# Two-layer trunk mixing S5 scans, gated linear attention and feed-forward blocks

A Trainium2 kernel in Tile, and a series of changes to it. Each change is traced through the code, then its result is given.

The kernel runs two layers, each a `mix` block (S5 scan, gated linear attention, GLU) followed by `ffn`, with the residual kept in `xT`. Weights are streamed through `Weights` as high and low `F32R` halves, and `dense` accumulates three products per block in a PSUM tile. Activations share one `act` tag with `NACT` slots of `[P, L]`, and PSUM is split into four `mm` and four `aux` tiles. The `manual_schedule` blocks fix the issue order of PE, Activation and SP, and of DVE in some regions; tracked dependencies and slot releases order the rest. In layer 0, `bg0` weaves the generators `prep_small`, `prep_v`, `prep_rot` and the one that builds `Wk` between the matmul blocks, as the letters of `TABLES` say.

## The inputs

The reference program's inputs, by name, type and shape:

~~~text
x: float32 [1, 512, 1024]
norm_mix: float32 [2, 1024]
w_in: float32 [2, 1024, 2064]
s5_lam_re: float32 [2, 32, 64]
s5_lam_im: float32 [2, 32, 64]
s5_b_re: float32 [2, 32, 64, 16]
s5_b_im: float32 [2, 32, 64, 16]
s5_c_re: float32 [2, 32, 16, 64]
s5_c_im: float32 [2, 32, 16, 64]
s5_d: float32 [2, 512]
s5_log_step: float32 [2, 32]
s5_w_glu: float32 [2, 512, 512]
s5_b_glu: float32 [2, 512]
s5_out_norm: float32 [2, 512]
gla_w_gate: float32 [2, 16, 256]
gla_b_gate: float32 [2, 256]
gla_out_norm: float32 [2, 512]
w_out: float32 [2, 1024, 1024]
norm_ffn: float32 [2, 1024]
w_ffn_in: float32 [2, 1024, 5632]
w_ffn_out: float32 [2, 2816, 1024]
norm_final: float32 [1024]
~~~

## The kernel

This version passes the check below. Parts that the changes do not touch are left out, as marked.

~~~python
import math
from contextlib import ExitStack
import numpy as np
import concourse.bass as bass
import concourse.tile as tile
from concourse import mybir
from concourse._compat import with_exitstack
F32 = mybir.dt.float32
F32R = mybir.dt.float32r
U32 = mybir.dt.uint32
AF = mybir.ActivationFunctionType
ALU = mybir.AluOpType
P = 128
L = 512
DM = 1024
KD = DM // P
DEPTH = 2
D_IN = 2064
DFF = 2816
NFF = DFF // P
EPS = 1e-6
NCH = 8
TS = 4
CS = 16
NB = 4
UB = 8
WARM = 9
AUXG = (1, 2)
NFULL = KD - 2
HL = L // 2
halfs = (slice(0, HL), slice(HL, L))
FIN_ORDER = (1, 0, 2, 3)
FIN_POOL = ((1, 0),)
FIN_SOLO = ((1, 1),)
FIN_ACT = ((1, 3),)
GLU_MID = 1
NORM_AT = 3
RF_AT = 4
POOL_W = (17,)
FF_PARTS = (3, 4, 5, 5, 5)
O_Q, O_K, O_V, O_G, O_R = 512, 768, 1024, 1536, 2048
SMALL = {}
# ... lines 43 to 49 left out
NSMALL = _off
NHEAD = SMALL["wgate"][0]
NROT = 16 + P // 16
CONST = {}
# ... lines 54 to 57 left out
NCONST = _off
NCST = NCONST - NROT
# ... lines 60 to 73 left out
TAIL = [("glu", n) for n in range(4)] + [("s5", n) for n in range(KD)] + [("gla", n) for n in range(KD)]
# ... lines 75 to 102 left out
ORDER = block_order()
BIDX = {b: i for i, b in enumerate(ORDER)}
NUNIT = len(ORDER) // UB
assert NUNIT * UB == len(ORDER) == len(BIDX)
class Weights:
    LOOK = 2
# ... lines 109 to 112 left out
    def load(self, upto):
        while self.next_raw <= min(upto, DEPTH * NUNIT - 1):
            u = self.next_raw
            t = self.pool.tile([P, UB * P], F32, tag="raw", name=f"raw{u}", bufs=2)
# ... lines 117 to 119 left out
    def head(self):
        raw = self.raw.pop(0)
        hi = self.pool.tile([P, UB * P], F32R, tag="whi", name="whi0", bufs=3)
        lo = self.pool.tile([P, UB * P], F32R, tag="wlo", name="wlo0", bufs=3)
        self.split[0] = (hi, lo)
        self.next_split = 1
        for a, b in ((0, 2), (2, 8)):
            s = slice(a * P, b * P)
            self.nc.scalar.copy(hi[:, s], raw[:, s])
            self.nc.vector.tensor_tensor(lo[:, s], raw[:, s], hi[:, s].bitcast(F32), op=ALU.subtract)
            yield
    def ensure(self, u):
        while self.next_split <= min(u + self.LOOK, DEPTH * NUNIT - 1):
# ... lines 133 to 135 left out
            hi = self.pool.tile([P, UB * P], F32R, tag="whi", name=f"whi{v}", bufs=3)
            lo = self.pool.tile([P, UB * P], F32R, tag="wlo", name=f"wlo{v}", bufs=3)
# ... lines 138 to 146 left out
    def get(self, l, blk, width=1):
# ... lines 148 to 150 left out
        self.ensure(u)
        self.at = l * NUNIT * UB + b + width - 1
        hi, lo = self.split[u]
        return hi[:, s:s + width * P], lo[:, s:s + width * P]
@with_exitstack
def tile_trunk(
    ctx: ExitStack,
    tc: tile.TileContext,
    xt: bass.AP,
    wst: bass.AP,
    wr: bass.AP,
    small: bass.AP,
    s5l: bass.AP,
    s5bc: bass.AP,
    const: bass.AP,
    out: bass.AP,
):
    nc = tc.nc
    PS = bass.MemoryType.PSUM
    cp = ctx.enter_context(tc.tile_pool(name="cp", bufs=1))
    wp = ctx.enter_context(tc.tile_pool(name="wp", bufs=1))
    ap = ctx.enter_context(tc.tile_pool(name="ap", bufs=1))
    pp = ctx.enter_context(tc.tile_pool(name="pp", bufs=1, space=PS))
    NACT = 41
    def act(name, dt=F32, shape=(P, L)):
        return ap.tile(list(shape), dt, tag="act", name=name, bufs=NACT)
    def psum(name, tag="mm"):
        return pp.tile([P, L], F32, tag=tag, name=name, bufs=4)
    W = Weights(tc, wp, wst)
    xall = cp.tile([P, NHEAD + KD * L], F32, name="xall")
    xT = [xall[:, NHEAD + k * L:NHEAD + (k + 1) * L] for k in range(KD)]
    cst = cp.tile([P, NCST], F32, name="cst")
    sml = [cp.tile([P, NSMALL], F32, name=f"sml{l}") for l in range(DEPTH)]
    lam = cp.tile([P, 3, DEPTH, 16], F32, name="lam")
    cidx_t = cp.tile([P, NROT], F32, name="cidx_t")
    ones_r = cp.tile([P, P], F32R, name="ones")
    ones = ones_r.bitcast(F32)
    bias = cp.tile([P, 4], F32, name="bias")
# ... lines 189 to 194 left out
    GELU = "gelu_apprx_tanh_and_others"
    LNEXP, SILU = "natural_log_exp_and_others", "silu_and_others"
    def startup():
        table(LNEXP)
        raw0 = wp.tile([P, UB * P], F32, tag="raw", name="raw0", bufs=2)
# ... lines 200 to 217 left out
        nc.vector.memset(ones, 1.0)
        warm = psum("warm", "aux")
        for _ in range(WARM):
            nc.tensor.matmul(warm[:, 0:P], ones, ones, start=True, stop=True)
        nc.vector.memset(bias[:, 0:1], EPS)
        nc.vector.memset(bias[:, 1:2], 1.0)
        nc.vector.memset(bias[:, 2:3], math.pi / 2)
    def C(n):
        a, b = CONST[n]
        return cst[:, a:b]
    def S(l, n):
        a, b = SMALL[n]
        if l == 0 and b <= NHEAD:
            return xall[:, a:b]
        return sml[l][:, a:b]
    Wk = cp.tile([P, 2, 16, P], F32, name="Wk")
    Vx = cp.tile([P, 16, 2, TS + 1, 2, 16], F32, name="Vx")
    Tz = cp.tile([P, 16, P], F32, name="Tz")
    qz = [[cp.tile([P, 4, 2, 64], F32, name=f"qz{hp}{i}") for i in range(2)] for hp in range(2)]
    cosT = cp.tile([P, 16, P], F32, name="cosT")
    sinT = cp.tile([P, 16, P], F32, name="sinT")
    M, A, SB = ALU.mult, ALU.add, ALU.subtract
    RND = 1.5 * 2.0 ** 23
    NS = DEPTH * 16
    sp = {}
    def prep_small():
        v = nc.vector
        def st(n):
            sp[n] = cp.tile([P, NS], F32, name=f"sp_{n}")
            return sp[n]
# ... lines 248 to 253 left out
        def tt(o, a, b, op):
            v.tensor_tensor(o, a, b, op=op)
# ... lines 256 to 261 left out
        nc.scalar.activation(mag, dl, AF.Exp)
        nc.scalar.activation(mag4, dl, AF.Exp, scale=float(TS))
        kk, r0, ab, sn, cs = tm(), tm(), tm(), tm(), tm()
        v.tensor_scalar(kk, th, 1.0 / (2 * math.pi), RND, op0=M, op1=A)
# ... lines 266 to 272 left out
        PIF = 3.1415925
        v.tensor_scalar(r0, r0, PIF, -PIF, op0=ALU.min, op1=ALU.max)
        rho, rk, rhi, rlo = tm(), tm(), st("rhi"), st("rlo")
        v.tensor_scalar(rho, r0, TS / (2 * math.pi), None, op0=M)
        v.tensor_scalar(rk, rho, RND, -RND, op0=A, op1=A)
        tt(rho, rho, rk, SB)
        v.tensor_scalar(rhi, rho, 192.0, -192.0, op0=A, op1=A)
        tt(rlo, rho, rhi, SB)
        yield
        table(SILU)
        nc.scalar.activation(ab, r0, AF.Abs)
        nc.scalar.activation(sn, r0, AF.Sin)
        nc.scalar.activation(cs, ab, AF.Sin, scale=-1.0, bias=b_hpi)
        table(LNEXP)
        ar, ai = st("a1r"), st("a1i")
        tt(ar, mag, cs, M)
        tt(ai, mag, sn, M)
        yield
        am, t1, t2, t3, t4 = kk, step, dl, ab, r0
        fr, fi = st("fr"), st("fi")
        v.tensor_scalar(am, ar, -1.0, None, op0=A)
        tt(t1, am, lr, M)
        tt(t2, ai, li, M)
        tt(t1, t1, t2, A)
        tt(t3, ai, lr, M)
        tt(t4, am, li, M)
        tt(t3, t3, t4, SB)
# ... lines 300 to 302 left out
        v.reciprocal(t2, t2)
        tt(fr, t1, t2, M)
        tt(fi, t3, t2, M)
        def cmul(n, x, y):
            r, i = st(f"a{n}r"), st(f"a{n}i")
            xr, xi, yr, yi = sp[f"a{x}r"], sp[f"a{x}i"], sp[f"a{y}r"], sp[f"a{y}i"]
            tt(r, xr, yr, M)
            tt(t1, xi, yi, M)
            tt(r, r, t1, SB)
            tt(i, xr, yi, M)
            tt(t1, xi, yr, M)
            tt(i, i, t1, A)
        yield
        cmul(2, 1, 1)
        yield
        cmul(3, 2, 1)
        yield
        cmul(4, 2, 2)
    def bcast(a, shape, axis):
        return a.unsqueeze(axis).to_broadcast(list(shape))
    def spv(n, l):
        return sp[n][:, 16 * l:16 * l + 16]
    g3 = [P, 16, 16]
    def v3(t, i=0):
        return t[:, 256 * i:256 * i + 256].rearrange("p (a b) -> p a b", a=16)
    def v4(t):
        return t.rearrange("p (a b) -> p a b", a=4)
    def prep_load(l, blks=None):
        bcs = []
        for i in range(2):
            t = act(f"bc{l}{i}")
            nc.sync.dma_start(t, s5bc[l][:, 512 * i:512 * i + 512])
            bcs.append(t)
        idd = act(f"idd{l}")[:, 0:P]
        nc.sync.dma_start(idd, s5bc[l][:, 4 * 256:])
        return bcs, blks or zeros(f"bk{l}"), idd
    def zeros(name):
        r = []
        for i in range(2):
            t = act(f"{name}{i}")
            nc.gpsimd.memset(t, 0.0)
            r.append(t)
        return r
    def blk4(t):
        return t.rearrange("p (a b c) -> p a b c", a=16, b=2)
    def cplx(e, l, xr, xi, yr, yi, dst_r, dst_i, conj=False):
        ta, tb = act(f"pt{l}"), act(f"pt{l}")
        u = [v3(ta, 0), v3(ta, 1), v3(tb, 0), v3(tb, 1)]
        e.tensor_tensor(u[0], xr, bcast(yr, g3, 2), op=M)
        e.tensor_tensor(u[1], xi, bcast(yi, g3, 2), op=M)
        e.tensor_tensor(u[2], xr, bcast(yi, g3, 2), op=M)
        e.tensor_tensor(u[3], xi, bcast(yr, g3, 2), op=M)
        for o, a, b in dst_r(u[0], u[1]):
            e.tensor_tensor(o, a, b, op=A if conj else SB)
        for o, a, b in dst_i(u[2], u[3]):
            if conj:
                e.tensor_tensor(o, b, a, op=SB)
            else:
                e.tensor_tensor(o, a, b, op=A)
    def halves(t):
        def f(a, b):
            return [
                (t[64 * g:64 * g + 64, :, g, :], a[64 * g:64 * g + 64], b[64 * g:64 * g + 64])
                for g in range(2)
            ]
        return f
    def prep_w(l, e, pl):
        bcs, bk, _ = pl
        bb = act(f"bb{l}")
# ... lines 372 to 383 left out
        def place(part, d, tr):
            for q in range(4):
                nc.sync.dma_start(
                    Wk[32 * d:32 * d + 32, part, :, 32 * q:32 * q + 32],
                    tr[32 * q:32 * q + 32].rearrange("p (a r) -> p a r", a=16),
                )
        def flat(t):
            return t.rearrange("p a b -> p (a b)")
        ws = {
            1: [act(f"wk{l}{i}") for i in range(2)],
            2: [flat(cosT[:, a:a + 4]) for a in (8, 12)],
            3: [flat(sinT[:, a:a + 4]) for a in (8, 12)],
        }
        for n in (2, 3, 1):
            w = ws[n]
            for t in w:
                nc.gpsimd.memset(t, 0.0)
            if n > 1:
                cplx(nc.gpsimd, l, bbr, bbi, spv(f"a{n}r", l), spv(f"a{n}i", l),
                     halves(blk4(w[0])), halves(blk4(w[1])))
        moved = [to_w(bk[0], 0, 3)]
        yield
        place(*moved.pop())
        moved.append(to_w(bk[1], 1, 3))
        yield
        place(*moved.pop())
        cplx(e, l, bbr, bbi, spv("a1r", l), spv("a1i", l), halves(blk4(ws[1][0])), halves(blk4(ws[1][1])))
        yield
        for n in (1, 2, 3):
            for i in range(2):
                if moved:
                    place(*moved.pop())
                moved.append(to_w(ws[n][i], i, 3 - n))
                yield
        place(*moved.pop())
        yield
    def prep_w_pe(l, pl):
        bcs, bk, _ = pl
        bb = act(f"bb{l}")
        bbr, bbi = v3(bb, 0), v3(bb, 1)
        cplx(nc.vector, l, v3(bcs[0], 0), v3(bcs[0], 1), spv("fr", l), spv("fi", l),
             lambda a, b: [(bbr, a, b)], lambda a, b: [(bbi, a, b)])
        yield
        def flat(t):
            return t.rearrange("p a b -> p (a b)")
        ws = [
            bk,
            [act(f"wk{l}{i}") for i in range(2)],
            [flat(cosT[:, a:a + 4]) for a in (8, 12)],
            [flat(sinT[:, a:a + 4]) for a in (8, 12)],
        ]
        def power(n, e):
            cplx(e, l, bbr, bbi, spv(f"a{n}r", l), spv(f"a{n}i", l), halves(blk4(ws[n][0])), halves(blk4(ws[n][1])))
        for n in (2, 3, 1):
            for t in ws[n]:
                nc.gpsimd.memset(t, 0.0)
        power(2, nc.gpsimd)
        power(3, nc.gpsimd)
        yield
        for g in range(2):
            h = slice(64 * g, 64 * g + 64)
            nc.scalar.copy(blk4(bk[0])[h, :, g, :], bbr[h])
            nc.scalar.copy(blk4(bk[1])[h, :, g, :], bbi[h])
        power(1, nc.vector)
        yield
        for b in range(NB):
            for part in range(2):
                ps = psum(f"wt{l}{b}{part}", "aux")
                for j in range(4):
                    c = 32 * (4 * b + j)
                    for n in range(TS):
                        d = TS - 1 - n
                        nc.tensor.matmul(
                            ps[32 * d:32 * d + 32, j * P:(j + 1) * P], ws[n][part][:, c:c + 32], C("ident"),
                            start=True, stop=True,
                        )
                nc.scalar.copy(Wk[:, part, 4 * b:4 * b + 4].rearrange("p a b -> p (a b)"), ps)
            yield
    def prep_v(l, e, pl):
        bcs, bk, idd = pl
        cr, nci = v3(bcs[1], 0), v3(bcs[1], 1)
        nc.scalar.mul(nci, nci, -1.0)
        for g in range(2):
            h = slice(64 * g, 64 * g + 64)
            nc.scalar.copy(Vx[h, :, 0, 0, g, :], cr[h])
            nc.scalar.copy(Vx[h, :, 1, 0, g, :], nci[h])
        for n in (1, 2, 3, 4):
            cplx(e[n - 1], l, cr, nci, spv(f"a{n}r", l), spv(f"a{n}i", l),
                 halves(Vx[:, :, 0, n]), halves(Vx[:, :, 1, n]), conj=True)
            yield
        ps = psum(f"kt{l}", "aux")
        for j in range(4):
            for part in range(2):
                for b in range(NB):
                    pr = 4 * b + j
                    nc.tensor.matmul(
                        ps[32 * b:32 * b + 32, j * P:(j + 1) * P], bk[part][:, 32 * pr:32 * pr + 32],
                        Vx[:, pr, part, 0:TS].rearrange("p a b c -> p (a b c)"),
                        start=(part == 0), stop=(part == 1),
                    )
        for b in range(NB):
            sl = slice(4 * b, 4 * b + 4)
            r = slice(32 * b, 32 * b + 32)
            kv = v4(ps)[r]
            nc.vector.tensor_tensor(
                Tz[0:32, sl, 0:32], kv[:, :, 0:32],
                idd[r].rearrange("p (a b) -> p a b", a=4), op=A,
            )
            nc.scalar.copy(Tz[0:32, sl, 32:P], kv[:, :, 32:P])
            for t in range(1, TS):
                nc.scalar.copy(Tz[32 * t:32 * t + 32, sl, 32 * t:P], Tz[0:32, sl, 0:P - 32 * t])
            yield
    def prep_rot(l, e):
        sl = slice(16 * l, 16 * l + 16)
        sh = [P, 16, NROT]
        def v16(t):
            return t[:, 0:16 * NROT].rearrange("p (a b) -> p a b", a=16)
        cidx = bcast(cidx_t, sh, 1)
        f, k, g = act(f"rf{l}"), act(f"rk{l}"), act(f"rg{l}")
        v = nc.vector
        n = 16 * NROT
        v.tensor_tensor(v16(f), cidx, bcast(sp["rhi"][:, sl], sh, 2), op=M)
        v.tensor_scalar(k[:, 0:n], f[:, 0:n], RND, -RND, op0=A, op1=A)
        v.tensor_tensor(f[:, 0:n], f[:, 0:n], k[:, 0:n], op=SB)
        v.tensor_tensor(v16(g), cidx, bcast(sp["rlo"][:, sl], sh, 2), op=M)
        v.tensor_tensor(f[:, 0:n], f[:, 0:n], g[:, 0:n], op=A)
        v.tensor_scalar(k[:, 0:n], f[:, 0:n], RND, -RND, op0=A, op1=A)
        v.tensor_tensor(f[:, 0:n], f[:, 0:n], k[:, 0:n], op=SB)
        yield
        table(SILU)
        nc.scalar.activation(k[:, 0:n], f[:, 0:n], AF.Abs)
        nc.scalar.activation(g[:, 0:n], f[:, 0:n], AF.Sin, scale=6.283185)
        nc.scalar.activation(k[:, 0:n], k[:, 0:n], AF.Sin, scale=-6.283185, bias=b_hpi)
        yield
        for b in range(NB):
            so = slice(4 * b, 4 * b + 4)
            full = [P, 4, P // 16, 16]
            def fine(t):
                return v16(t)[:, so, 0:16].unsqueeze(2).to_broadcast(full)
            def coarse(t):
                return v16(t)[:, so, 16:NROT].unsqueeze(3).to_broadcast(full)
            def tv(t):
                return t.rearrange("p a (x y) -> p a x y", y=16)
            t = act(f"rt{l}{b}")
            tw = t.rearrange("p (a x y) -> p a x y", a=4, y=16)
            co, si = tv(cosT[:, so]), tv(sinT[:, so])
            e.tensor_tensor(co, coarse(k), fine(k), op=M)
            e.tensor_tensor(tw, coarse(g), fine(g), op=M)
            e.tensor_tensor(co, co, tw, op=SB)
            e.tensor_tensor(si, coarse(g), fine(k), op=M)
            e.tensor_tensor(tw, coarse(k), fine(g), op=M)
            e.tensor_tensor(si, si, tw, op=A)
            yield
# ... lines 537 to 586 left out
    def r_weights(l):
        raw = wraw.pop(l)
        t = wrs[l] = cp.tile([P, KD, 32], F32, tag="wrs", name=f"wrs{l}")
        nc.gpsimd.memset(t[:, :, 16:32], 0.0)
        nc.vector.tensor_tensor(t[:, :, 0:16], raw, bcast(S(l, "nmix"), [P, KD, 16], 2), op=M)
    def ntc(t):
        return t.rearrange("p (n t c) -> p n t c", n=NCH, t=TS)
    def nct(t):
        return t.rearrange("p (n c t) -> p n t c", n=NCH, t=TS)
    def mix(l, xp, nxt, bg):
        def dense(blkf, name, tag="mm", at=None):
            ps = psum(name, tag)
            for k in range(KD):
                hi, lo = W.get(l, blkf(k))
                mm3(ps, hi, lo, xp.h[k], xp.l[k], k == 0, k == KD - 1)
                if at and k in at:
                    at[k]()
            W.tick()
            flush()
            return ps
# ... lines 607 to 612 left out
        R = {}
        def norm(ssq):
            rstd = R["rstd"] = rstd_of(ssq, DM, f"mix{l}")
            pt = psum(f"rc{l}", "aux")
            for m in range(4):
                nc.tensor.matmul(
                    pt[:, m:m + 1], xp.ss.acc[:, m * P:(m + 1) * P], ones[:, 0:1],
                    start=True, stop=True,
                )
            rcol = R["rcol"] = cp.tile([P, 4], F32, tag="rcol", name=f"rcol{l}")
# ... lines 623 to 626 left out
        def pair(b0, b1, name):
            ps = [psum(f"{name}{i}") for i in range(2)]
            for i, k in [(i, k) for k in range(KD) for i in range(2)]:
                hi, lo = W.get(l, (b0, b1)[i](k))
                mm3(ps[i], hi, lo, xp.h[k], xp.l[k], k == 0, k == KD - 1)
            return ps
        def u_pair():
            ps = pair(lambda k: ("in", k, 0), lambda k: ("in", k, P), f"u{l}")
            r_tile()
            ssq = split(f"sqm{l}", xp.ss.acc) if l else xp.ss.acc
            def stats():
                norm(ssq)
                with tc.high_priority():
                    nc.vector.tensor_tensor(R["r"], R["psr"], R["rstd"], op=M)
                for b in range(2):
                    u_scale(b, ps[b])
                if l == 0:
                    bg()
                else:
                    u_copy(0)
                W.LOOK = 2
            if l == 0:
                W.LOOK = 1
            ps2 = dense(lambda k: ("in", k, 2 * P), f"u{l}2", at={NORM_AT: stats})
            gate_a(0)
            gate_a(1)
            u_scale(2, ps2)
            gate_c(0)
            gate_c(1)
            u_copy(l)
            if l == 0:
                bg()
        def u_tile(b, mid=None):
            ps = dense(lambda k: ("in", k, b * P), f"u{l}{b}")
            u_scale(b, ps)
            if mid is not None:
                mid()
            u_copy(1 + l)
            if l == 0:
                bg()
        def u_scale(b, ps):
            t = us[b] = act(f"us{l}{b}")
            nc.vector.tensor_tensor(t, ps, R["rstd"], op=M)
        def u_copy(b):
            u = act(f"U{l}{b}", F32, (P, 4, P))
            pv = ntc(us.pop(b))
            for j in range(4):
                for t in range(TS):
                    nc.scalar.copy(
                        u[32 * t:32 * t + 32, j].rearrange("p (n c) -> p n c", n=NCH),
                        pv[32 * j:32 * j + 32, :, t, :],
                    )
            U[b] = u
        def r_tile():
            psr = R["psr"] = psum(f"r{l}")
            for k0 in (0, 4):
                for j in range(4):
                    k = k0 + j
                    nc.tensor.matmul(
                        psr[32 * j:32 * j + 32], wr_s[:, k], xT[k], start=(k0 == 0), stop=(k0 == 4),
                    )
            R["r"] = act(f"rsb{l}")
        E, dec, qd, ki, ke = {}, {}, {}, {}, {}
        cums = {}
        def gate_a(hp):
            ps = psum(f"gt{l}{hp}", "aux")
            a = SMALL["wgate"][0] + hp * P
            nc.tensor.matmul(ps, sml[l][:, a:a + P], R["r"], start=True, stop=True)
            bg_ = S(l, "bgate")[:, hp:hp + 1]
            ab, mn = act(f"ab{l}{hp}"), act(f"mn{l}{hp}")
            table(LNEXP)
            nc.scalar.activation(nct(ab), ntc(ps), AF.Abs, bias=bg_, scale=1.0)
            with tc.high_priority():
                nc.vector.tensor_scalar(nct(mn), ntc(ps), bg_, 0.0, op0=A, op1=ALU.min)
            nc.scalar.activation(ab, ab, AF.Exp, scale=-1.0)
            nc.scalar.activation(ab, ab, AF.Ln, bias=b_one)
            cums[hp] = (ab, mn)
        def gate_c(hp):
            ab, mn = cums[hp]
            cum = ab
            with tc.high_priority():
                nc.vector.tensor_tensor(mn, mn, ab, op=SB)
                nc.vector.tensor_tensor_scan(cum, C("reset"), mn, 0.0, M, A)
                cv = cum.rearrange("p (n s) -> p n s", n=NCH)
                nc.vector.tensor_tensor(
                    mn.rearrange("p (n s) -> p n s", n=NCH), cv[:, :, 63:64].to_broadcast([P, NCH, 64]), cv,
                    op=SB,
                )
        def gate_b(hp):
            cum, mn = cums.pop(hp)
            e, ei, ee = act(f"E{l}{hp}"), act(f"Ei{l}{hp}"), act(f"Ee{l}{hp}")
            table(LNEXP)
            nc.scalar.activation(ntc(e), nct(cum), AF.Exp, scale=1.0 / 16)
            nc.scalar.activation(ntc(ei), nct(cum), AF.Exp, scale=-1.0 / 16)
            nc.scalar.activation(ntc(ee), nct(mn), AF.Exp, scale=1.0 / 16)
            d = dec[hp] = cp.tile([P, NCH], F32, tag=f"dec{hp}", name=f"dec{l}{hp}")
            nc.scalar.copy(d, e.rearrange("p (n s) -> p n s", n=NCH)[:, :, 63])
            E[hp] = (e, ei, ee)
        def gate_d(hp):
            e = E[hp][0]
            nc.vector.tensor_tensor(e, e, R["rstd"], op=M)
        def q_tile(hp):
            ps = dense(lambda k: ("in", k, O_Q + hp * P), f"q{l}{hp}")
            gate_d(hp)
            e = E[hp][0]
            for i in range(2):
                hf = slice(i * L // 2, (i + 1) * L // 2)
                for d in range(2):
                    r = slice(64 * d, 64 * d + 64)
                    nc.vector.scalar_tensor_tensor(
                        qz[hp][i][r, :, d], ps[r, hf].rearrange("p (n t) -> p n t", n=4), 0.125,
                        e[r, hf].rearrange("p (n t) -> p n t", n=4), op0=M, op1=M,
                    )
            qd[hp] = qz[hp]
        def k_tile(hp):
            ps = dense(lambda k: ("in", k, O_K + hp * P), f"k{l}{hp}")
            _, ei, ee = E[hp]
            nc.vector.tensor_tensor(ei, ps, ei, op=M)
            nc.vector.tensor_tensor(ee, ps, ee, op=M)
            ki[hp], ke[hp] = ei, ee
        rot = {}
        def s5_fwd(b):
            ps = [psum(f"x{l}{b}{i}", "aux") for i in range(2)]
            for part in range(2):
                for j in range(4):
                    nc.tensor.matmul(
                        ps[part][:, j * P:(j + 1) * P], Wk[:, part, 4 * b + j], U[b][:, j],
                        start=True, stop=True,
                    )
            co = cosT[:, 4 * b:4 * b + 4].rearrange("p a b -> p (a b)")
            si = sinT[:, 4 * b:4 * b + 4].rearrange("p a b -> p (a b)")
            v = nc.vector
            a1, a2, a3, a4 = (act(f"ro{l}{b}{i}") for i in range(4))
            v.tensor_tensor(a1, ps[0], co, op=M)
            v.tensor_tensor(a4, ps[0], si, op=M)
            v.tensor_tensor(a2, ps[1], si, op=M)
            v.tensor_tensor(a3, ps[1], co, op=M)
            pe = nc.gpsimd
            with tc.high_priority():
                pe.tensor_tensor(a1, a1, a2, op=A)
                pe.tensor_tensor(a3, a3, a4, op=SB)
            rot[b] = (a1, a2, a3, a4, co, si)
        def s5_scan(b):
            a1, a2, a3, a4, co, si = rot[b]
            for dst, src in ((a2, a1), (a4, a3)):
                for j in range(4):
                    cs = slice(j * P, (j + 1) * P)
                    c = 16 * l + 4 * b + j
                    nc.vector.tensor_tensor_scan(
                        dst[:, cs], sp["mag4"][:, c:c + 1].to_broadcast([P, P]), src[:, cs], 0.0, M, A
                    )
        sst5 = {}
        def s5_back(b):
            a1, a2, a3, a4, co, si = rot.pop(b)
            v = nc.vector
            b1, b2 = act(f"rp{l}{b}0"), act(f"rp{l}{b}1")
            sr, sm = act(f"sr{l}{b}"), act(f"sm{l}{b}")
            pe = nc.gpsimd
            with tc.high_priority():
                pe.memset(v4(sr)[:, :, 0:1], 0.0)
                pe.memset(v4(sm)[:, :, 0:1], 0.0)
            v.tensor_tensor(a1, a2, co, op=M)
            v.tensor_tensor(a3, a4, si, op=M)
            with tc.high_priority():
                pe.tensor_tensor(
                    v4(sr)[:, :, 1:P], v4(a1)[:, :, 0:P - 1], v4(a3)[:, :, 0:P - 1], op=SB
                )
            v.tensor_tensor(b1, a2, si, op=M)
            v.tensor_tensor(b2, a4, co, op=M)
            with tc.high_priority():
                pe.tensor_tensor(
                    v4(sm)[:, :, 1:P], v4(b1)[:, :, 0:P - 1], v4(b2)[:, :, 0:P - 1], op=A
                )
            sst5[b] = (sr, sm)
        y, yh = {}, {}
        def s5_y(b):
            sr, sm = sst5.pop(b)
            ps = psum(f"y{l}{b}", "aux")
            for j in range(4):
                o = ps[:, j * P:(j + 1) * P]
                pr = 4 * b + j
                cs = slice(j * P, (j + 1) * P)
                nc.tensor.matmul(o, Tz[:, pr], U[b][:, j], start=True, stop=False)
                for part, s_ in ((0, sr), (1, sm)):
                    nc.tensor.matmul(
                        o, Vx[:, pr, part, 1:].rearrange("p a b c -> p (a b c)"), s_[:, cs],
                        start=False, stop=(part == 1),
                    )
            t_ = y[b] = act(f"y{l}{b}")
            table(GELU)
            yv = ntc(t_)
            for j in range(4):
                for t in range(TS):
                    nc.scalar.activation(
                        yv[32 * j:32 * j + 32, :, t, :],
                        ps[32 * t:32 * t + 32, j * P:(j + 1) * P].rearrange("p (n c) -> p n c", n=NCH),
                        AF.Gelu_apprx_tanh,
                    )
        v_sb = []
        def v_tiles(mid):
            flush()
            vps = [psum(f"v{l}{m}") for m in range(4)]
            for k in range(KD):
                hi, lo = W.get(l, ("in", k, O_V), 4)
                for m in range(4):
                    ms = slice(m * P, (m + 1) * P)
                    nc.tensor.matmul(vps[m], xp.h[k][:, ms], hi, start=(k == 0), stop=False)
                    nc.tensor.matmul(vps[m], xp.h[k][:, ms], lo, start=False, stop=False)
                    nc.tensor.matmul(vps[m], xp.l[k][:, ms], hi, start=False, stop=(k == KD - 1))
                if k < KD - 1:
                    W.tick()
                for f in mid.get(k, ()):
                    f()
            for m in range(4):
                t = act(f"v{l}{m}")
                if m % 2:
                    nc.vector.tensor_scalar(t, vps[m], R["rcol"][:, m:m + 1], None, op0=M)
                else:
                    nc.scalar.mul(t, vps[m], R["rcol"][:, m:m + 1])
                v_sb.append(t)
            W.tick()
        keT, Sst, upds = [], [], {}
        def ke_t(hp):
            ps = psum(f"kT{l}{hp}", "aux")
            for m in range(4):
                ms = slice(m * P, (m + 1) * P)
                nc.tensor.transpose(ps[:, ms], ke[hp][:, ms], C("ident"))
            t = act(f"keT{l}{hp}")
            nc.scalar.copy(t, ps)
            keT.append(t)
        def upd_a(hp):
# ... lines 858 to 860 left out
            for n in range(NCH - 1):
                tk = slice(64 * (n % 2), 64 * (n % 2) + 64)
                for e in range(2):
                    nc.tensor.matmul(
                        ups[n % 2][64 * e:64 * e + 64, (n // 2) * P:(n // 2 + 1) * P],
                        keT[hp][tk, (n // 2) * P + 64 * e:(n // 2) * P + 64 * e + 64],
                        v_sb[n // 2][tk, (2 * hp + e) * P:(2 * hp + e + 1) * P],
                        start=True, stop=True,
                    )
            upds[hp] = ups
        def upd_b(hp):
            ups, sst = upds.pop(hp), Sst[hp]
            for n in range(NCH - 1):
                up = ups[n % 2][:, (n // 2) * P:(n // 2 + 1) * P]
                nxt_s = sst[(n + 1) // 4][:, (n + 1) % 4]
                if n == 0:
                    nc.vector.tensor_copy(nxt_s, up)
                else:
                    nc.vector.scalar_tensor_tensor(
                        nxt_s, sst[n // 4][:, n % 4], dec[hp][:, n:n + 1], up, op0=M, op1=A,
                    )
        scT = {}
        def score(hp):
            ps = psum(f"sc{l}{hp}", "aux")
            for n in range(NCH):
                p, m = n % 2, n // 2
                nc.tensor.matmul(
                    ps[64 * p:64 * p + 64, m * P:(m + 1) * P], ki[hp][:, 64 * n:64 * n + 64],
                    qd[hp][n // 4][:, n % 4].rearrange("p e t -> p (e t)"), start=True, stop=True,
                )
            for e in range(2):
                t = scT[2 * hp + e] = act(f"sc{l}{hp}{e}")
                nc.gpsimd.memset(t, 0.0)
                for p in range(2):
                    r = slice(64 * p, 64 * p + 64)
                    nc.vector.copy_predicated(
                        v4(t)[r, :, r], bcast(C("causal")[r, r], [64, 4, 64], 1).bitcast(U32),
                        v4(ps)[r, :, 64 * e:64 * e + 64],
                    )
        sg = {}
        def g_tile(h, at=None):
            ps = dense(lambda k: ("in", k, O_G + h * P), f"g{l}{h}", "aux" if h in AUXG else "mm", at)
            g = act(f"g{l}{h}")
            nc.vector.tensor_tensor(g, ps, R["rstd"], op=M)
            sg[h] = g
            if l == 0 and h < 3:
                table(SILU)
                nc.scalar.activation(g, g, AF.Silu)
                return
            t = act(f"th{l}{h}")
            if loaded[0] != SILU:
                table(GELU)
            nc.scalar.activation(t, g, AF.Tanh, scale=0.5)
            late.append(lambda: nc.vector.scalar_tensor_tensor(g, t, 1.0, g, op0=A, op1=M))
        o_sb, oss = {}, {}
        def o_half(hp, i):
            pm = psum(f"o{l}{hp}{i}", "aux")
            ps = pm.rearrange("p (n e t) -> p n e t", n=4, e=2)
            for j in range(2):
                m = 2 * i + j
                for e in range(2):
                    h = 2 * hp + e
                    nc.tensor.matmul(
                        ps[:, 2 * j:2 * j + 2, e], v_sb[m][:, h * P:(h + 1) * P],
                        scT[h][:, m * P:(m + 1) * P], start=j == 0 and e == 0, stop=False,
                    )
                for n in (2 * m, 2 * m + 1):
# ... lines 928 to 944 left out
        hbias = cp.tile([P, 4], F32, tag="hb", name=f"hb{l}")
        hg = cp.tile([P, 8], F32, tag="hg", name=f"hg{l}")
# ... lines 947 to 986 left out
        def s5_evac(n, ps):
            t = act(f"wo{l}{n}")
            nc.vector.tensor_tensor(t, ps, R["s5"], op=M)
            nc.gpsimd.tensor_tensor(xT[n], xT[n], t, op=A)
        def w_s5(n):
            if n == 0:
                R["s5q"] = split(f"sqs{l}", ss.acc)
            ps = psum(f"wo{l}s{n}")
            for k in range(4):
                hi, lo = W.get(l, ("out", k, n * P))
# ... lines 997 to 1003 left out
        def y_split(b):
            yh[b] = split(f"yg{l}{b}", y[b])
        if l > 0:
            u_pair()
            u_tile(3, lambda: (gate_b(0), gate_b(1)))
            s5_fwd(0)
            s5_scan(0)
            q_tile(0)
            s5_back(0)
            s5_fwd(1)
            s5_scan(1)
            k_tile(0)
            u_copy(3)
            q_tile(1)
            s5_y(0)
            s5_back(1)
            s5_fwd(2)
            s5_scan(2)
            k_tile(1)
            s5_y(1)
            s5_back(2)
            s5_fwd(3)
            s5_scan(3)
            g_tile(0)
            ke_t(0)
            ke_t(1)
            s5_back(3)
            g_tile(1)
            s5_y(2)
            g_tile(2)
            y_split(0)
            y_split(1)
            y_split(2)
            v_tiles({2: [lambda: score(0)], 4: [lambda: score(1)]})
            s5_y(3)
            y_split(3)
            g_tile(3)
        else:
            region.enter_context(tc.manual_schedule(engines={mybir.EngineType.DVE}))
            u_pair()
            u_tile(3, lambda: (gate_b(0), gate_b(1)))
            q_tile(0)
            bg()
            k_tile(0)
            bg()
            u_copy(2)
            q_tile(1)
            bg()
            u_copy(3)
            k_tile(1)
            g_tile(0, {4: bg})
            bg()
            g_tile(1)
            s5_fwd(0)
            ke_t(0)
            bg()
            s5_scan(0)
            g_tile(2)
            ke_t(1)
            s5_back(0)
            s5_fwd(1)
            bg()
            s5_scan(1)
            region.close()
            def s5(b):
                s5_fwd(b)
                s5_scan(b)
            v_tiles({
                0: [bg],
                1: [lambda: s5_back(1), bg],
                2: [bg],
                3: [lambda: s5_y(0), lambda: s5(2), bg],
                4: [lambda: score(0), bg],
                5: [lambda: s5_back(2)],
                6: [lambda: s5_y(1), lambda: s5(3)],
                7: [lambda: score(1), lambda: s5_back(3)],
            })
            y_split(0)
            s5_y(2)
            y_split(1)
            g_tile(3)
            y_split(2)
            s5_y(3)
            late.append(lambda: y_split(3))
        upd_a(0)
        upd_b(0)
        flush()
        hooks = {
            ("glu", 1): lambda: upd_a(1),
            ("glu", 2): lambda: (o_half(0, 0), o_half(0, 1)),
            ("glu", 3): lambda: o_half(1, 0),
        }
        after = {
            ("glu", 1): lambda: upd_b(1),
            ("glu", 3): lambda: o_half(1, 1),
        }
        steps = (("r0", "r1"), ("o0", "r2"), ("o1", "r3"), ("o2",), ("o3",))
        after.update({
            ("s5", n): lambda fs=fs: [(gla_rstd if f == "r" else gla_out)(int(h)) for f, h in fs]
            for n, fs in enumerate(steps)
        })
        for key in TAIL:
# ... lines 1106 to 1110 left out
            if key in after:
                after[key]()
    def ffn(l, xp, nxt, bg):
        parts = ff_plan()
        rstd = [None]
# ... lines 1116 to 1162 left out
        def ff_end(part):
            blk = {(n, k): W.get(l, ("fout", k, n * P)) for n in range(NFULL, KD) for k in part}
            def tile_half(n, h, at=None, *pre):
                ps = psum(f"fo{l}{n}{h}")
                c = halfs[h]
# ... lines 1168 to 1191 left out
    class Final:
# ... lines 1193 to 1213 left out
        def scale(self, h, order):
            for i in order:
                o = act(f"fin{h}{i}", F32, (P, 2, HL))
                for k in (2 * i, 2 * i + 1):
                    x, y = xT[k][:, halfs[h]], o[:, k % 2]
                    if k >= NFULL:
                        nc.vector.scalar_tensor_tensor(y, x, self.gain[:, k:k + 1], self.r[h], op0=M, op1=M)
                    else:
                        (nc.gpsimd if (h, i) in FIN_POOL else nc.vector).tensor_tensor(y, x, self.r[h], op=M)
                    if (h, i) in FIN_SOLO:
                        nc.sync.dma_start(out[h][:, k], y)
                if (h, i) in FIN_SOLO:
                    continue
                (nc.scalar if (h, i) in FIN_ACT else nc.sync).dma_start(out[h][:, 2 * i:2 * i + 2], o)
    def chain(*gens):
        for g in gens:
            yield from g
    def drain(g):
        for _ in g:
            pass
    with tc.manual_schedule(engines={mybir.EngineType.PE, mybir.EngineType.Activation, mybir.EngineType.SP}):
        startup()
        xp = XPrep(0, "nmix")
        small_ = prep_small()
        rots = prep_rot(0, nc.gpsimd)
        nc.gpsimd.memset(Vx, 0.0)
        nc.gpsimd.memset(Tz, 0.0)
        for t in qz[0] + qz[1]:
            nc.gpsimd.memset(t, 0.0)
        blks = zeros("bk0")
        head = W.head()
        next(head)
        for k in range(KD):
            xp.split(k)
            if k == 1:
                next(head)
            if k == 3:
                W.LOOK = 1
# ... lines 1252 to 1254 left out
        W.LOOK = 2
        next(small_)
        r_weights(0)
        W.ensure(0)
        for k in range(KD - 3, KD):
            xp.ss.add(xT[k])
        pl = prep_load(0, blks)
        nc.sync.dma_start(cst, const[:, 0:NCST])
        next(small_)
        nc.sync.dma_start(sml[1], small[1])
        pw_ = prep_w_pe(0, pl)
        pv_ = prep_v(0, 4 * [nc.gpsimd], pl)
        next(pv_)
        step0 = [0]
        TABLES = (
            "s", "", "wssv", "wsr", "wr", "r", "rw", "wv", "wv", "wr", "r", "v", "v", "v", "v",
        )
        def bg0():
            i = step0[0]
            step0[0] += 1
            for c in TABLES[i] if i < len(TABLES) else "":
                next({"s": small_, "v": pv_, "w": pw_, "r": rots}[c], None)
        for l in range(DEPTH):
            xf = XPrep(l, "nffn")
            mix(l, xp, xf, bg0)
            if l + 1 < DEPTH:
                xp = XPrep(l + 1, "nmix")
                side = {}
                def bg1():
                    if not side:
                        wr_load(l + 1)
                        side["pl"], side["n"] = prep_load(l + 1), 0
                        return
                    if "g" not in side:
                        r_weights(l + 1)
                        side["g"] = chain(
                            prep_w(l + 1, nc.gpsimd, side["pl"]),
                            prep_v(l + 1, 4 * [nc.gpsimd], side["pl"]),
                            prep_rot(l + 1, nc.gpsimd),
                        )
                    side["n"] += 1
                    for _ in range(1 if side["n"] < 12 else 2):
                        next(side["g"], None)
                with tc.manual_schedule(engines={mybir.EngineType.DVE}):
# ... lines 1299 to 1348 left out
    def putc(n, v):
        const[:, CONST[n][0]:CONST[n][1]] = v
# ... lines 1351 to 1358 left out
_INS = ["xt", "wst", "wr", "small", "s5l", "s5bc", "const"]
def kernel(**inputs):
# ... lines 1361 to 1365 left out
    for name in _INS:
        arrays[f"in_{name}_dram"] = arr[name]
        args.append(nc.dram_tensor(f"in_{name}_dram", arr[name].shape, F32, kind="ExternalInput").ap())
    args.append(nc.dram_tensor("out_0_dram", (2, P, KD, HL), F32, kind="ExternalOutput").ap())
# ... lines 1370 to 1377 left out
~~~

## The check

Each version is built for the chip and then run in the instruction-level simulator with its race detector on. The run must end, and the outputs must be finite and agree with the reference within bounds. A version can fail by a data race (a PSUM bank conflict among them), a semaphore race, a deadlock, NaN or inf, wrong values, a read of memory that it has not written, or a refusal by the build. The simulator fills memory that was never written with NaN and refuses most reads of bytes that still belong to an earlier tile. Tile gives a tile its slot at its first write; tiles of one tag take their slots in the order in which the code first writes them, while other ready work may be reordered; a deadlock over slots is found when the kernel is built.

## Change 1, to the kernel above

This one passes the check and is taken as given; a later change starts from it.

~~~diff
--- before.py
+++ after.py
@@ -898,8 +898,8 @@
                         v4(ps)[r, :, 64 * e:64 * e + 64],
                     )
         sg = {}
-        def g_tile(h, at=None):
-            ps = dense(lambda k: ("in", k, O_G + h * P), f"g{l}{h}", "aux" if h in AUXG else "mm", at)
+        def g_tile(h):
+            ps = dense(lambda k: ("in", k, O_G + h * P), f"g{l}{h}", "aux" if h in AUXG else "mm")
             g = act(f"g{l}{h}")
             nc.vector.tensor_tensor(g, ps, R["rstd"], op=M)
             sg[h] = g
@@ -1051,32 +1051,30 @@
             bg()
             u_copy(3)
             k_tile(1)
-            g_tile(0, {4: bg})
+            bg()
+            g_tile(0)
             bg()
             g_tile(1)
-            s5_fwd(0)
             ke_t(0)
             bg()
-            s5_scan(0)
             g_tile(2)
             ke_t(1)
-            s5_back(0)
-            s5_fwd(1)
+            s5_fwd(0)
             bg()
-            s5_scan(1)
+            s5_scan(0)
             region.close()
             def s5(b):
                 s5_fwd(b)
                 s5_scan(b)
             v_tiles({
-                0: [bg],
-                1: [lambda: s5_back(1), bg],
-                2: [bg],
-                3: [lambda: s5_y(0), lambda: s5(2), bg],
-                4: [lambda: score(0), bg],
-                5: [lambda: s5_back(2)],
+                0: [lambda: s5_back(0), bg],
+                1: [lambda: s5(1), bg],
+                2: [lambda: score(0), bg],
+                3: [lambda: s5_back(1), bg],
+                4: [lambda: s5_y(0), lambda: s5(2), bg],
+                5: [lambda: score(1), lambda: s5_back(2), bg],
                 6: [lambda: s5_y(1), lambda: s5(3)],
-                7: [lambda: score(1), lambda: s5_back(3)],
+                7: [lambda: s5_back(3)],
             })
             y_split(0)
             s5_y(2)
~~~

## Change 2, on top of change 1

This one passes the check and is taken as given; some later changes start from it.

~~~diff
--- before.py
+++ after.py
@@ -287,7 +287,6 @@
         ar, ai = st("a1r"), st("a1i")
         tt(ar, mag, cs, M)
         tt(ai, mag, sn, M)
-        yield
         am, t1, t2, t3, t4 = kk, step, dl, ab, r0
         fr, fi = st("fr"), st("fi")
         v.tensor_scalar(am, ar, -1.0, None, op0=A)
@@ -642,26 +641,24 @@
                     u_scale(b, ps[b])
                 if l == 0:
                     bg()
-                else:
-                    u_copy(0)
+                u_copy(0)
                 W.LOOK = 2
             if l == 0:
                 W.LOOK = 1
             ps2 = dense(lambda k: ("in", k, 2 * P), f"u{l}2", at={NORM_AT: stats})
             gate_a(0)
             gate_a(1)
-            u_scale(2, ps2)
+            u_copy(1)
             gate_c(0)
             gate_c(1)
-            u_copy(l)
-            if l == 0:
-                bg()
+            u_scale(2, ps2)
+            u_copy(2)
         def u_tile(b, mid=None):
             ps = dense(lambda k: ("in", k, b * P), f"u{l}{b}")
             u_scale(b, ps)
             if mid is not None:
                 mid()
-            u_copy(1 + l)
+            u_copy(b)
             if l == 0:
                 bg()
         def u_scale(b, ps):
@@ -719,11 +716,11 @@
             nc.scalar.activation(ntc(e), nct(cum), AF.Exp, scale=1.0 / 16)
             nc.scalar.activation(ntc(ei), nct(cum), AF.Exp, scale=-1.0 / 16)
             nc.scalar.activation(ntc(ee), nct(mn), AF.Exp, scale=1.0 / 16)
-            d = dec[hp] = cp.tile([P, NCH], F32, tag=f"dec{hp}", name=f"dec{l}{hp}")
-            nc.scalar.copy(d, e.rearrange("p (n s) -> p n s", n=NCH)[:, :, 63])
             E[hp] = (e, ei, ee)
         def gate_d(hp):
             e = E[hp][0]
+            d = dec[hp] = cp.tile([P, NCH], F32, tag=f"dec{hp}", name=f"dec{l}{hp}")
+            nc.vector.tensor_copy(d, e.rearrange("p (n s) -> p n s", n=NCH)[:, :, 63])
             nc.vector.tensor_tensor(e, e, R["rstd"], op=M)
         def q_tile(hp):
             ps = dense(lambda k: ("in", k, O_Q + hp * P), f"q{l}{hp}")
@@ -1013,7 +1010,6 @@
             s5_fwd(1)
             s5_scan(1)
             k_tile(0)
-            u_copy(3)
             q_tile(1)
             s5_y(0)
             s5_back(1)
@@ -1041,15 +1037,15 @@
         else:
             region.enter_context(tc.manual_schedule(engines={mybir.EngineType.DVE}))
             u_pair()
+            bg()
+            bg()
             u_tile(3, lambda: (gate_b(0), gate_b(1)))
             q_tile(0)
             bg()
             k_tile(0)
             bg()
-            u_copy(2)
             q_tile(1)
             bg()
-            u_copy(3)
             k_tile(1)
             bg()
             g_tile(0)
@@ -1259,13 +1255,14 @@
         pl = prep_load(0, blks)
         nc.sync.dma_start(cst, const[:, 0:NCST])
         next(small_)
+        next(rots)
         nc.sync.dma_start(sml[1], small[1])
-        pw_ = prep_w_pe(0, pl)
-        pv_ = prep_v(0, 4 * [nc.gpsimd], pl)
+        pw_ = prep_w(0, nc.vector, pl)
+        pv_ = prep_v(0, 3 * [nc.gpsimd] + [nc.vector], pl)
         next(pv_)
         step0 = [0]
         TABLES = (
-            "s", "", "wssv", "wsr", "wr", "r", "rw", "wv", "wv", "wr", "r", "v", "v", "v", "v",
+            "sssvw", "w", "", "ww", "w", "wr", "wwr", "wwr", "wv", "v", "r", "v", "r", "v", "", "v", "v",
         )
         def bg0():
             i = step0[0]
~~~

## Change 3, on top of change 2

~~~diff
--- before.py
+++ after.py
@@ -171,7 +171,7 @@
     wp = ctx.enter_context(tc.tile_pool(name="wp", bufs=1))
     ap = ctx.enter_context(tc.tile_pool(name="ap", bufs=1))
     pp = ctx.enter_context(tc.tile_pool(name="pp", bufs=1, space=PS))
-    NACT = 41
+    NACT = 37
     def act(name, dt=F32, shape=(P, L)):
         return ap.tile(list(shape), dt, tag="act", name=name, bufs=NACT)
     def psum(name, tag="mm"):
@@ -234,6 +234,7 @@
     Vx = cp.tile([P, 16, 2, TS + 1, 2, 16], F32, name="Vx")
     Tz = cp.tile([P, 16, P], F32, name="Tz")
     qz = [[cp.tile([P, 4, 2, 64], F32, name=f"qz{hp}{i}") for i in range(2)] for hp in range(2)]
+    scz = [cp.tile([P, L], F32, name=f"scz{h}") for h in range(4)]
     cosT = cp.tile([P, 16, P], F32, name="cosT")
     sinT = cp.tile([P, 16, P], F32, name="sinT")
     M, A, SB = ALU.mult, ALU.add, ALU.subtract
@@ -313,9 +314,7 @@
             tt(i, i, t1, A)
         yield
         cmul(2, 1, 1)
-        yield
         cmul(3, 2, 1)
-        yield
         cmul(4, 2, 2)
     def bcast(a, shape, axis):
         return a.unsqueeze(axis).to_broadcast(list(shape))
@@ -416,48 +415,6 @@
                 yield
         place(*moved.pop())
         yield
-    def prep_w_pe(l, pl):
-        bcs, bk, _ = pl
-        bb = act(f"bb{l}")
-        bbr, bbi = v3(bb, 0), v3(bb, 1)
-        cplx(nc.vector, l, v3(bcs[0], 0), v3(bcs[0], 1), spv("fr", l), spv("fi", l),
-             lambda a, b: [(bbr, a, b)], lambda a, b: [(bbi, a, b)])
-        yield
-        def flat(t):
-            return t.rearrange("p a b -> p (a b)")
-        ws = [
-            bk,
-            [act(f"wk{l}{i}") for i in range(2)],
-            [flat(cosT[:, a:a + 4]) for a in (8, 12)],
-            [flat(sinT[:, a:a + 4]) for a in (8, 12)],
-        ]
-        def power(n, e):
-            cplx(e, l, bbr, bbi, spv(f"a{n}r", l), spv(f"a{n}i", l), halves(blk4(ws[n][0])), halves(blk4(ws[n][1])))
-        for n in (2, 3, 1):
-            for t in ws[n]:
-                nc.gpsimd.memset(t, 0.0)
-        power(2, nc.gpsimd)
-        power(3, nc.gpsimd)
-        yield
-        for g in range(2):
-            h = slice(64 * g, 64 * g + 64)
-            nc.scalar.copy(blk4(bk[0])[h, :, g, :], bbr[h])
-            nc.scalar.copy(blk4(bk[1])[h, :, g, :], bbi[h])
-        power(1, nc.vector)
-        yield
-        for b in range(NB):
-            for part in range(2):
-                ps = psum(f"wt{l}{b}{part}", "aux")
-                for j in range(4):
-                    c = 32 * (4 * b + j)
-                    for n in range(TS):
-                        d = TS - 1 - n
-                        nc.tensor.matmul(
-                            ps[32 * d:32 * d + 32, j * P:(j + 1) * P], ws[n][part][:, c:c + 32], C("ident"),
-                            start=True, stop=True,
-                        )
-                nc.scalar.copy(Wk[:, part, 4 * b:4 * b + 4].rearrange("p a b -> p (a b)"), ps)
-            yield
     def prep_v(l, e, pl):
         bcs, bk, idd = pl
         cr, nci = v3(bcs[1], 0), v3(bcs[1], 1)
@@ -886,8 +843,7 @@
                     qd[hp][n // 4][:, n % 4].rearrange("p e t -> p (e t)"), start=True, stop=True,
                 )
             for e in range(2):
-                t = scT[2 * hp + e] = act(f"sc{l}{hp}{e}")
-                nc.gpsimd.memset(t, 0.0)
+                t = scT[2 * hp + e] = scz[2 * hp + e]
                 for p in range(2):
                     r = slice(64 * p, 64 * p + 64)
                     nc.vector.copy_predicated(
@@ -1052,12 +1008,12 @@
             bg()
             g_tile(1)
             ke_t(0)
-            bg()
-            g_tile(2)
-            ke_t(1)
             s5_fwd(0)
             bg()
             s5_scan(0)
+            g_tile(2)
+            ke_t(1)
+            bg()
             region.close()
             def s5(b):
                 s5_fwd(b)
@@ -1232,7 +1188,7 @@
         rots = prep_rot(0, nc.gpsimd)
         nc.gpsimd.memset(Vx, 0.0)
         nc.gpsimd.memset(Tz, 0.0)
-        for t in qz[0] + qz[1]:
+        for t in qz[0] + qz[1] + scz:
             nc.gpsimd.memset(t, 0.0)
         blks = zeros("bk0")
         head = W.head()
~~~

The change replaces the zeroed `act` tiles of `score` with persistent `scz` buffers cleared at startup, cuts `NACT` to 37, merges the `cmul` steps, deletes `prep_w_pe` and moves `s5_fwd(0)` earlier. Two things are to be checked: whether `scz` is zero outside the causal positions whenever `o_half` reads it in either layer, and whether 37 `act` slots serve every first write without a circular wait.

`score` writes `scz` only through `copy_predicated` under `C("causal")`, into `v4(t)[r, :, r]`. Startup clears all four tiles, both layers write the same masked positions, and layer 1's write waits for layer 0's reads of the same tile. The rest stays zero for `o_half`.

`scz` saves slots only from `score` on. At `ei` of `gate_b(1)` `act` already holds sixteen `xp` operands, `R["rstd"]`, `bcs[1]`, two `bk`, `idd`, `f`, `k` and `g` of `prep_rot`, `bb`, two `wk`, three `U`, `us[3]`, `ab`, `mn`, three tiles of `E[0]` and the new `e`: 37 of 37.

Activation is in fixed order, so `us[3]` (`u_copy(3)`), `mn` and the `prep_rot` tiles wait behind `ei`, and `ab` is read by `ei`'s own write. `bb` is freed by the n = 1 `cplx` of entry 3, whose `pt` tiles queue after `ei`. DVE, also fixed, stops there, ahead of `gate_d(0)`, `q_tile(0)` and `k_tile(0)`, which still use `E[0]`. The remaining tiles have readers later still. `ei` waits for a slot that only its own write or work behind it can release.

Verdict: it deadlocks.

Result: the version deadlocked.

~~~text
DeadlockException: Deadlock detected!
Tile hb1_4810 (needed by I-4812, InstTensorScalarPtr from kernel.py::900) is waiting for a slot of tag 'hb' of pool 'cp' (bufs=1); all of that tag's slots are held by hb0_287.
Tile hg1_4811 (needed by I-4813, InstTensorScalarPtr from kernel.py::901) is waiting for a slot of tag 'hg' of pool 'cp' (bufs=1); all of that tag's slots are held by hg0_288.
[cut]
~~~

## Change 4, to the kernel above

~~~diff
--- before.py
+++ after.py
@@ -719,11 +719,11 @@
             nc.scalar.activation(ntc(e), nct(cum), AF.Exp, scale=1.0 / 16)
             nc.scalar.activation(ntc(ei), nct(cum), AF.Exp, scale=-1.0 / 16)
             nc.scalar.activation(ntc(ee), nct(mn), AF.Exp, scale=1.0 / 16)
-            d = dec[hp] = cp.tile([P, NCH], F32, tag=f"dec{hp}", name=f"dec{l}{hp}")
-            nc.scalar.copy(d, e.rearrange("p (n s) -> p n s", n=NCH)[:, :, 63])
             E[hp] = (e, ei, ee)
         def gate_d(hp):
             e = E[hp][0]
+            d = dec[hp] = cp.tile([P, NCH], F32, tag=f"dec{hp}", name=f"dec{l}{hp}")
+            nc.vector.tensor_copy(d, e.rearrange("p (n s) -> p n s", n=NCH)[:, :, 63])
             nc.vector.tensor_tensor(e, e, R["rstd"], op=M)
         def q_tile(hp):
             ps = dense(lambda k: ("in", k, O_Q + hp * P), f"q{l}{hp}")
@@ -898,8 +898,8 @@
                         v4(ps)[r, :, 64 * e:64 * e + 64],
                     )
         sg = {}
-        def g_tile(h, at=None):
-            ps = dense(lambda k: ("in", k, O_G + h * P), f"g{l}{h}", "aux" if h in AUXG else "mm", at)
+        def g_tile(h):
+            ps = dense(lambda k: ("in", k, O_G + h * P), f"g{l}{h}", "aux" if h in AUXG else "mm")
             g = act(f"g{l}{h}")
             nc.vector.tensor_tensor(g, ps, R["rstd"], op=M)
             sg[h] = g
@@ -1047,11 +1047,12 @@
             k_tile(0)
             bg()
             u_copy(2)
+            u_copy(3)
             q_tile(1)
             bg()
-            u_copy(3)
             k_tile(1)
-            g_tile(0, {4: bg})
+            bg()
+            g_tile(0)
             bg()
             g_tile(1)
             s5_fwd(0)
@@ -1267,7 +1268,7 @@
         next(pv_)
         step0 = [0]
         TABLES = (
-            "s", "", "wssv", "wsr", "wr", "r", "rw", "wv", "wv", "wr", "r", "v", "v", "v", "v",
+            "s", "", "wssv", "wsr", "wr", "r", "r", "wwv", "wwv", "r", "r", "v", "v", "v", "v",
         )
         def bg0():
             i = step0[0]
~~~

The change fills `dec` on the vector engine in `gate_d`, drops `g_tile`'s `at` hook, moves `u_copy(3)` before `q_tile(1)` and regroups the `w` steps in `TABLES`. Two things are to be checked: whether `dec` takes column 63 of `e` before `R["rstd"]` scales it, and whether each `Wk` block is written before its `s5_fwd` and before `prep_rot` overwrites `ws[2]` and `ws[3]`.

`gate_d` traces `nc.vector.tensor_copy(d, ...)`, which reads column 63 of every chunk of `e`, and then the in-place `nc.vector.tensor_tensor(e, e, R["rstd"], op=M)`. Both touch tile `e`, so the write is held behind the read and `dec` takes the unscaled decay. `gate_d(hp)` runs in `q_tile(hp)`, and `upd_b(hp)` reads `dec[hp]` only after `v_tiles`.

The new `TABLES` puts `Wk` blocks 0 and 1 in entry 7 and blocks 2 and 3 in entry 8. `s5_fwd(0)` is traced after entry 7, `s5_fwd(1)` after entry 8, and `s5(2)` and `s5(3)` in hooks 3 and 6 of `v_tiles`. `prep_rot` writes slices 0 to 7 in entries 5 and 6; slices 8 to 15, which are `ws[2]` and `ws[3]`, come in entries 9 and 10, after the last block.

Slots fit too: `u_copy(3)` trades `us[3]` for `U[3]`, and the `wk` pair ends in entry 8. Entry 9 then finds 39 live `act` tiles and its `rt` tile is the 40th of 41.

Verdict: it passes the check.

Result: the version passed the check.

## Change 5, on top of change 4

~~~diff
--- before.py
+++ after.py
@@ -719,11 +719,11 @@
             nc.scalar.activation(ntc(e), nct(cum), AF.Exp, scale=1.0 / 16)
             nc.scalar.activation(ntc(ei), nct(cum), AF.Exp, scale=-1.0 / 16)
             nc.scalar.activation(ntc(ee), nct(mn), AF.Exp, scale=1.0 / 16)
+            d = dec[hp] = cp.tile([P, NCH], F32, tag=f"dec{hp}", name=f"dec{l}{hp}")
+            nc.scalar.copy(d, e.rearrange("p (n s) -> p n s", n=NCH)[:, :, 63])
             E[hp] = (e, ei, ee)
         def gate_d(hp):
             e = E[hp][0]
-            d = dec[hp] = cp.tile([P, NCH], F32, tag=f"dec{hp}", name=f"dec{l}{hp}")
-            nc.vector.tensor_copy(d, e.rearrange("p (n s) -> p n s", n=NCH)[:, :, 63])
             nc.vector.tensor_tensor(e, e, R["rstd"], op=M)
         def q_tile(hp):
             ps = dense(lambda k: ("in", k, O_Q + hp * P), f"q{l}{hp}")
@@ -1047,9 +1047,9 @@
             k_tile(0)
             bg()
             u_copy(2)
-            u_copy(3)
             q_tile(1)
             bg()
+            u_copy(3)
             k_tile(1)
             bg()
             g_tile(0)
@@ -1268,7 +1268,7 @@
         next(pv_)
         step0 = [0]
         TABLES = (
-            "s", "", "wssv", "wsr", "wr", "r", "r", "wwv", "wwv", "r", "r", "v", "v", "v", "v",
+            "s", "", "wssv", "wsr", "wr", "r", "rw", "wv", "wv", "wr", "r", "v", "v", "v", "v",
         )
         def bg0():
             i = step0[0]
~~~

The change returns the `dec` copy to the scalar engine in `gate_b`, puts `u_copy(3)` back after `q_tile(1)`, and spreads the `w` steps of `TABLES` over four entries. Two things are to be checked: whether `prep_w_pe`'s last block is traced before `prep_rot` overwrites the powers in `cosT` and `sinT`, and whether `Wk` block 0 is written before `s5_fwd(0)` reads it.

`prep_w_pe` takes seven steps; the `w` letters put its first three in entries 2, 3 and 4 and blocks 0 to 3 in entries 6, 7, 8 and 9. Entry 9 is `"wr"`, and `bg0` runs letters left to right, so block 3's matmuls on `ws[2]` and `ws[3]` are traced before `prep_rot` writes quarter 2, slices 8 to 11. That write waits for the matmuls as a tracked write after read. Quarters 0 and 1, in entries 5 and 6, touch slices 0 to 7 only.

Block 0 is written in entry 6, called after `k_tile(1)`; `s5_fwd(0)` follows entry 7 and `g_tile(1)`. Block 1, in entry 7, precedes `s5_fwd(1)`. The scalar copy into `dec` stands in `gate_b`, before `gate_d` scales `e`.

The order in entry 9 also serves the slots. After `s5_fwd(1)` 41 `act` tiles are live, two of them the `wk` pair. Block 3 is their last reader, so they go first, and the `rt` tile of quarter 2 makes 40.

Verdict: it passes the check.

Result: the version passed the check.

## Change 6, on top of change 5

~~~diff
--- before.py
+++ after.py
@@ -1047,9 +1047,9 @@
             k_tile(0)
             bg()
             u_copy(2)
+            u_copy(3)
             q_tile(1)
             bg()
-            u_copy(3)
             k_tile(1)
             bg()
             g_tile(0)
@@ -1268,7 +1268,7 @@
         next(pv_)
         step0 = [0]
         TABLES = (
-            "s", "", "wssv", "wsr", "wr", "r", "rw", "wv", "wv", "wr", "r", "v", "v", "v", "v",
+            "s", "", "wssv", "wsr", "wr", "r", "r", "wwv", "wwv", "r", "r", "v", "v", "v", "v",
         )
         def bg0():
             i = step0[0]
~~~

The change moves layer 0's `u_copy(3)` ahead of `q_tile(1)` and pairs the last four `w` steps of `TABLES` in two entries. Two things are to be checked: whether `act` and `aux` slots can still be released in the fixed engine orders with `U[3]` and the `wt` tiles written there, and whether each `Wk` block is written before the `s5_fwd` that reads it.

`u_copy(3)` reads `us[3]`, written by `u_scale(3)` back in `u_tile(3)`, so the move trades one `act` tile for another earlier and keeps the total. Each `wt` tile's `nc.scalar.copy(Wk[...], ps)` is traced before the next opens, so in traced order they need one `aux` slot at a time. At `s5_fwd(0)` 35 `act` tiles are live, its four make 39 and `ke_t(0)` makes 40. Entry 8 then runs the last two blocks, drops the `wk` pair, and gives its `v` step two `pt` tiles: 39. `s5_back(0)` adds `sr` and `sm` to 37, `s5_fwd(1)` four to 35, and entry 9's `rt` tile makes 40 of 41.

`TABLES` writes `Wk` blocks 0 and 1 in entry 7 and blocks 2 and 3 in entry 8. `s5_fwd(0)` is traced after entry 7 and `s5_fwd(1)` after entry 8; `s5(2)` and `s5(3)` come in hooks 3 and 6 of `v_tiles`. `prep_rot` reaches `ws[2]` and `ws[3]` in entry 9, when no block is left.

Verdict: it passes the check.

Result: the version passed the check.

## Change 7, on top of change 5

~~~diff
--- before.py
+++ after.py
@@ -1268,7 +1268,7 @@
         next(pv_)
         step0 = [0]
         TABLES = (
-            "s", "", "wssv", "wsr", "wr", "r", "rw", "wv", "wv", "wr", "r", "v", "v", "v", "v",
+            "s", "", "wssv", "wsr", "wr", "r", "rw", "wv", "wv", "rw", "r", "v", "v", "v", "v",
         )
         def bg0():
             i = step0[0]
~~~

The change swaps the two letters of one `TABLES` entry, so that `bg0` advances `rots` before `pw_` in that call. Two things are to be checked: whether `ws[2]` and `ws[3]` hold the powers when the `prep_w_pe` step of that entry reads them from `cosT` and `sinT`, and whether `Wk`, `cosT` and `sinT` are complete for `s5_fwd(2)` and `s5_fwd(3)`.

Entry 9 now traces quarter 2 of `prep_rot` first. It writes `cosT[:, 8:12]` and `sinT[:, 8:12]`, which are `ws[2][0]` and `ws[3][0]`; block 3 of `prep_w_pe` then reads rotations as powers. That fault would show only in values, and slots are assigned at build. Before `s5_fwd(2)` and `s5_fwd(3)`, all blocks and quarters are traced.

The quarter's `rt` tile needs an `act` slot. Live are sixteen `xp` operands, `R["rstd"]`, two `ki`, four `U`, two `bk`, `idd`, three `g`, two `keT`, `sr`, `sm`, two of `prep_rot`, two `wk` and the four of `s5_fwd(1)`: 41 of 41.

The `wk` pair is freed by block 3's matmuls. Among these, in PE's fixed order, is the read of `ws[2][0]`, which waits for `e.tensor_tensor(co, co, tw, op=SB)`, and `tw` is that `rt` tile. The other operands of later matmuls wait behind PE; `prep_rot` reads its own two again after `rt`; `R["rstd"]`, `idd` and the `g` tiles have readers later still; `s5_back(1)` must first write `sr`, queued after `rt`. The circle is closed.

Verdict: it deadlocks.

Result: the version deadlocked.

~~~text
DeadlockException: Deadlock detected!
Tile hb1_4906 (needed by I-4908, InstTensorScalarPtr from kernel.py::947) is waiting for a slot of tag 'hb' of pool 'cp' (bufs=1); all of that tag's slots are held by hb0_254.
Tile hg1_4907 (needed by I-4909, InstTensorScalarPtr from kernel.py::948) is waiting for a slot of tag 'hg' of pool 'cp' (bufs=1); all of that tag's slots are held by hg0_255.
Tile raw16_1266 (needed by I-1267, InstDMACopy from kernel.py::119) is waiting for a slot of tag 'raw' of pool 'wp' (bufs=2); all of that tag's slots are held by raw14_1046, raw15_1181.
[cut]
~~~

## Change 8, on top of change 2

~~~diff
--- before.py
+++ after.py
@@ -171,7 +171,7 @@
     wp = ctx.enter_context(tc.tile_pool(name="wp", bufs=1))
     ap = ctx.enter_context(tc.tile_pool(name="ap", bufs=1))
     pp = ctx.enter_context(tc.tile_pool(name="pp", bufs=1, space=PS))
-    NACT = 41
+    NACT = 37
     def act(name, dt=F32, shape=(P, L)):
         return ap.tile(list(shape), dt, tag="act", name=name, bufs=NACT)
     def psum(name, tag="mm"):
@@ -313,9 +313,7 @@
             tt(i, i, t1, A)
         yield
         cmul(2, 1, 1)
-        yield
         cmul(3, 2, 1)
-        yield
         cmul(4, 2, 2)
     def bcast(a, shape, axis):
         return a.unsqueeze(axis).to_broadcast(list(shape))
@@ -416,48 +414,6 @@
                 yield
         place(*moved.pop())
         yield
-    def prep_w_pe(l, pl):
-        bcs, bk, _ = pl
-        bb = act(f"bb{l}")
-        bbr, bbi = v3(bb, 0), v3(bb, 1)
-        cplx(nc.vector, l, v3(bcs[0], 0), v3(bcs[0], 1), spv("fr", l), spv("fi", l),
-             lambda a, b: [(bbr, a, b)], lambda a, b: [(bbi, a, b)])
-        yield
-        def flat(t):
-            return t.rearrange("p a b -> p (a b)")
-        ws = [
-            bk,
-            [act(f"wk{l}{i}") for i in range(2)],
-            [flat(cosT[:, a:a + 4]) for a in (8, 12)],
-            [flat(sinT[:, a:a + 4]) for a in (8, 12)],
-        ]
-        def power(n, e):
-            cplx(e, l, bbr, bbi, spv(f"a{n}r", l), spv(f"a{n}i", l), halves(blk4(ws[n][0])), halves(blk4(ws[n][1])))
-        for n in (2, 3, 1):
-            for t in ws[n]:
-                nc.gpsimd.memset(t, 0.0)
-        power(2, nc.gpsimd)
-        power(3, nc.gpsimd)
-        yield
-        for g in range(2):
-            h = slice(64 * g, 64 * g + 64)
-            nc.scalar.copy(blk4(bk[0])[h, :, g, :], bbr[h])
-            nc.scalar.copy(blk4(bk[1])[h, :, g, :], bbi[h])
-        power(1, nc.vector)
-        yield
-        for b in range(NB):
-            for part in range(2):
-                ps = psum(f"wt{l}{b}{part}", "aux")
-                for j in range(4):
-                    c = 32 * (4 * b + j)
-                    for n in range(TS):
-                        d = TS - 1 - n
-                        nc.tensor.matmul(
-                            ps[32 * d:32 * d + 32, j * P:(j + 1) * P], ws[n][part][:, c:c + 32], C("ident"),
-                            start=True, stop=True,
-                        )
-                nc.scalar.copy(Wk[:, part, 4 * b:4 * b + 4].rearrange("p a b -> p (a b)"), ps)
-            yield
     def prep_v(l, e, pl):
         bcs, bk, idd = pl
         cr, nci = v3(bcs[1], 0), v3(bcs[1], 1)
@@ -1052,12 +1008,12 @@
             bg()
             g_tile(1)
             ke_t(0)
-            bg()
-            g_tile(2)
-            ke_t(1)
             s5_fwd(0)
             bg()
             s5_scan(0)
+            g_tile(2)
+            ke_t(1)
+            bg()
             region.close()
             def s5(b):
                 s5_fwd(b)
~~~

The change lowers `NACT` from 41 to 37, merges the `cmul` steps of `prep_small`, deletes `prep_w_pe`, and moves `s5_fwd(0)` and `s5_scan(0)` ahead of `g_tile(2)`. Two things are to be checked: whether every `place` into `Wk` is traced before `s5_fwd(0)` reads it, and whether 37 `act` slots, with `score`'s tiles among them, serve every first write without a circular wait.

The eleven `w` letters of `TABLES` finish in entry 8, which closes `prep_w` with its last `place`; `s5_fwd(0)` is traced after that, behind `g_tile(1)` and `ke_t(0)`. The `Wk` reads are in order.

The slots run out much earlier, in the `mid` of `u_tile(3)`, before `score` opens any tile. When `gate_b(1)` has written `e`, `act` holds sixteen `xp` operands, `R["rstd"]`, four tiles of `pl` (`bcs[1]`, two `bk`, `idd`), three of `prep_rot`, `bb` and two `wk`, `U[0]` to `U[2]`, `us[3]`, `ab`, `mn`, `E[0]`'s three and that `e`: 37 of 37. The next line writes `ei`, the 38th.

`ab`, `mn`, `us[3]` and the `prep_rot` tiles are still used on Activation, whose fixed order has stopped at `ei`. The n = 1 `cplx` of entry 3, last reader of `bb`, needs `pt` tiles, which come after `ei`. Behind it on the fixed DVE order stand `gate_d(0)`, `q_tile(0)` and `k_tile(0)`, which still use `E[0]`. All other tiles are read later, so no slot can free.

Verdict: it deadlocks.

Result: the version deadlocked.

~~~text
DeadlockException: Deadlock detected!
Tile hb1_4810 (needed by I-4812, InstTensorScalarPtr from kernel.py::900) is waiting for a slot of tag 'hb' of pool 'cp' (bufs=1); all of that tag's slots are held by hb0_279.
Tile hg1_4811 (needed by I-4813, InstTensorScalarPtr from kernel.py::901) is waiting for a slot of tag 'hg' of pool 'cp' (bufs=1); all of that tag's slots are held by hg0_280.
[cut]
~~~
